# A change to a kernel

A Trainium2 kernel in raw Bass. Each change is traced through the code before it is run; then its result is given, and at the end why.

## The inputs

From the reference program:

~~~python
D_MODEL = 1024
BATCH = 1
SEQ = 512
DEPTH = 2
GRID_W = 64
CTX_LEN = 256
GROUP_W = D_MODEL // 4
D_MIX = 4 * GROUP_W
NA_HEADS = 4
NA_HD = GROUP_W // NA_HEADS
NA_KH = 8
NA_KW = 16
MLA_HEADS = 4
MLA_NOPE = 64
MLA_ROPE = 32
MLA_V = GROUP_W // MLA_HEADS
MLA_Q_RANK = 256
MLA_KV_RANK = 128
DIFF_HEADS = 4
DIFF_V = GROUP_W // DIFF_HEADS
DIFF_QK = DIFF_V // 2
SSD_D_INNER = GROUP_W
SSD_HD = 64
SSD_HEADS = SSD_D_INNER // SSD_HD
SSD_GROUPS = 2
SSD_STATE = 128
SSD_CONV = 5
SSD_CHUNK = 64
SSD_XBC = SSD_D_INNER + 2 * SSD_GROUPS * SSD_STATE
NA_IN = 3 * NA_HEADS * NA_HD
MLA_IN = MLA_Q_RANK + MLA_KV_RANK + MLA_ROPE
DIFF_IN = 2 * DIFF_HEADS * 2 * DIFF_QK + DIFF_HEADS * DIFF_V
SSD_IN = SSD_D_INNER + SSD_XBC + 2 * SSD_HEADS
N_IN = NA_IN + MLA_IN + DIFF_IN + SSD_IN
SPLIT_AT = [NA_IN, NA_IN + MLA_IN, NA_IN + MLA_IN + DIFF_IN]
ROPE_DIM = 32
ROPE_BASE = 10000.0
Q_BLOCK = 128
MOE_GROUPS = 4
MOE_EPG = 4
MOE_EXPERTS = MOE_GROUPS * MOE_EPG
MOE_TOP_K = 2
~~~

The reference program's inputs, by name, type and shape:

~~~text
x: float32 [1, 512, 1024]
c: float32 [1, 1024]
ctx: float32 [1, 256, 1024]
c_ctx: float32 [1024]
w_mod: float32 [2, 1024, 6144]
b_mod: float32 [2, 6144]
g_mix: float32 [2, 1024]
w_in: float32 [2, 1024, 2984]
w_out: float32 [2, 1024, 1024]
na_g_q: float32 [2, 64]
na_g_k: float32 [2, 64]
na_rel_bias: float32 [2, 4, 15, 31]
mla_g_qa: float32 [2, 256]
mla_w_qb: float32 [2, 256, 384]
mla_g_kva: float32 [2, 128]
mla_w_kvb: float32 [2, 128, 512]
mla_g_q: float32 [2, 96]
mla_g_k: float32 [2, 96]
diff_g_q: float32 [2, 32]
diff_g_k: float32 [2, 32]
diff_lambda: float32 [2, 4, 32]
diff_g_sub: float32 [2, 64]
ssd_conv_w: float32 [2, 5, 768]
ssd_conv_b: float32 [2, 768]
ssd_dt_bias: float32 [2, 2, 4]
ssd_a_log: float32 [2, 2, 4]
ssd_d: float32 [2, 2, 4]
ssd_g_norm: float32 [2, 256]
g_ffn: float32 [2, 1024]
moe_w_group: float32 [2, 1024, 4]
moe_b_group: float32 [2, 4]
moe_w_expert: float32 [2, 1024, 16]
moe_b_expert: float32 [2, 16]
moe_w_gate: float32 [2, 16, 1024, 512]
moe_w_up: float32 [2, 16, 1024, 512]
moe_w_down: float32 [2, 16, 512, 1024]
~~~

## The kernel

This version passes the check below. Parts that the changes do not touch are left out, as marked.

~~~python
from contextlib import ExitStack
import math
import numpy as np
import concourse.bass as bass
from concourse import mybir
ALU = mybir.AluOpType
ACT = mybir.ActivationFunctionType
AX = mybir.AxisListType
F32 = mybir.dt.float32
I32 = mybir.dt.int32
P = 128
D = 1024
# ... lines 13 to 18 left out
CT = CTX // P
# ... lines 20 to 118 left out
    for L in range(LAYERS):
# ... lines 120 to 146 left out
def build(nc, io, out):
    st = ExitStack()
    with st:
        sems = {}
        def S(name):
            if name not in sems:
                sems[name] = st.enter_context(nc.semaphore(name))
            return sems[name]
# ... lines 155 to 176 left out
        PS = st.enter_context(nc.psum_tensor("ps", [P, 8, 512], F32))
# ... lines 178 to 288 left out
        for L in range(LAYERS):
# ... lines 290 to 364 left out
        for L in range(LAYERS):
# ... lines 366 to 368 left out
        for L, dd, t in SU:
# ... lines 370 to 411 left out
        OT0 = [0, NT]
        OTN = [NT, NT - CT]
# ... lines 414 to 429 left out
        def ncol(L, kind, n=P):
# ... lines 431 to 524 left out
        def _(sp):
# ... lines 526 to 560 left out
            for L in range(LAYERS):
# ... lines 562 to 665 left out
                for q in range(2):
                    sp.wait_ge(S(f"f_out{q}"), 16 * (NT // 2 * L + OTN[L] // 2))
# ... lines 668 to 688 left out
        def _(pe):
# ... lines 690 to 978 left out
                    pe.wait_ge(S("xdt_done"), w + 1)
                    if w >= 1:
                        pe.wait_ge(S("state_done"), w)
                    if t in out_tiles(L):
                        pe.wait_ge(S("m_done"), YU[w] + 1)
                        if YU[w] >= 1:
                            pe.wait_ge(S("y_done"), YU[w])
                        x0 = xcol(t)
                        for h in range(HEADS):
                            pe.matmul(PS[:, 3, h * HD:(h + 1) * HD], Mb(w, h), xdt(w)[:, h * HD:(h + 1) * HD],
                                      start=True, stop=True)
                        for g in range(2):
                            last = pe.matmul(PS[:, 3, 256 + g * P:256 + (g + 1) * P], xbcT[:, 4 + g, x0:x0 + P],
                                             state(dd)[:, g * P:(g + 1) * P], start=True, stop=True)
                        last.then_inc(S("y_ps"), 1)
                    for g in range(2):
                        last = pe.matmul(PS[:, 6, g * P:(g + 1) * P], xB[:, t, 256 + g * P:256 + (g + 1) * P],
                                         xdte(w)[:, g * P:(g + 1) * P], start=True, stop=True)
                    last.then_inc(S("st_ps"), 1)
            def out_proj(L):
                for par in range(2):
                    pe.wait_ge(S(f"at_ev{par}"), slots_before(L, par))
                    pe.wait_ge(S(f"fin_ev{par}"), (FIN0[L] + len(FIN[L])) // 2)
                pe.wait_ge(S("wo_in"), 48 * (L + 1))
                for n in range(STEPS):
                    q, m = n // DC, n % DC
                    a, b = OUT_SEGS[L][q]
                    if n >= 2:
                        pe.wait_ge(S("op_ev"), STEPS * L + n - 1)
                    for c in range(DC):
                        last = pe.matmul(PS[:, 4 + n % 2, 0:b - a], wo(c, m), oT[:, c, a:b], start=(c == 0), stop=(c == DC - 1))
                    last.then_inc(S("op_ps"), 1)
                    if n >= 2:
                        mid_sums(L, n - 2)
                    if L == 0 and n in MOD_WITH_OUT:
                        i = MOD_WITH_OUT[n]
                        if i > MOD_P:
                            mod_columns(i - 1)
                        mod_job(i)
                if L == 0:
                    mod_columns(MOD_ROUTE - 1)
                mid_sums(L, STEPS - 2)
                logits(L, 0)
                mid_sums(L, STEPS - 1)
                logits(L, 1)
            def mid_sums(L, n):
                q, m = n // DC, n % DC
                a, b = OUT_SEGS[L][q]
                pe.wait_ge(S("sq_done"), sq_base(L, 1) + n + 1)
                pe.matmul(PS[:, 6 + q, 0:b - a], ones, sq2[:, n % 2, 0:b - a], start=(m == 0), stop=(m == DC - 1)
                          ).then_inc(S("sq_used"), 1)
            def logits(L, q):
                a, b = OUT_SEGS[L][q]
                pe.wait_ge(S("wr_in"), 32 * (L + 1))
                for c in range(DC):
                    pe.wait_ge(S("fT_ready"), STEPS * L + DC * q + c + 1)
                    g = c % 4
                    last = pe.matmul(PS[32 * g:32 * g + 32, 6 + q, 0:b - a], wr[:, c, :], aT[:, c, a:b], start=(c < 4), stop=(c >= 4),
                                     skip_group_check=True)
                last.then_inc(S("lgT_ps"), 1)
            def fill_clock(n):
                for _ in range(n):
                    pe.matmul(PS[:, 7, :], ident, K[:, C_ID:C_ID + 512], start=True, stop=True)
            def route_and_rows(L):
                tl = out_tiles(L)
                t0, T = tl[0], len(tl)
                pe.wait_ge(S("lgT_ev"), L + 1)
                for t in tl:
                    last = pe.matmul(PS[:, 4, t * 20:(t + 1) * 20], lgT[:, t * P:(t + 1) * P], K[:, C_SEL:C_SEL + 20], start=True, stop=True,
                                     skip_group_check=True)
                last.then_inc(S("lg_ps"), 1)
                for i, t in enumerate(tl):
                    if i == T - 2 + L:
                        fill_clock(3 * L)
                        ranks(L)
                    if i >= 2:
                        pe.wait_ge(S("ftok_a"), OT0[L] + i - 1)
                    for c in range(DC):
                        last = pe.transpose(PS[:, 2 * (i % 2) + c // 4, (c % 4) * P:(c % 4 + 1) * P],
                                            aT[:, c, t * P:(t + 1) * P], ident)
# ... lines 1059 to 1066 stand in the diff
                if L == LAYERS - 1:
                    for i, t in enumerate(tl[:2]):
                        residual_rows(i, t)
                    pe.wait_ge(S("ftok_a"), OT0[L] + T + 2)
                    for c in range(DC):
                        g = mod4[:, L, 40 + c, 0:1]
                        q = c // 2
                        last = pe.matmul(PS[32 * q:32 * q + 32, 2, (c % 2) * P:(c % 2 + 1) * P], bc(g, (0, 32)), ident,
                                         start=True, stop=True, skip_group_check=True)
                    last.then_inc(S("ftok_ps"), 1)
                if L == 0:
                    pe.wait_ge(S("ftok_a"), OT0[L] + T)
                    for i in range(MOD_ROUTE, MOD_LATE):
                        mod_job(i)
                if L == LAYERS - 1:
                    pe.wait_ge(S("gates_ready"), 1)
                    for i, t in enumerate(tl[2:], 2):
                        residual_rows(i, t)
                fill_clock(2 if L else 7)
                pe.wait_ge(S("oh_ready"), L + 1)
                jobs_ = [(k, t) for k in range(TOPK) for t in range(T)]
                for n_, (k, t) in enumerate(jobs_):
                    last = pe.matmul(PS[:, 6, 0:NBMAX], oh_row[:, k, t, :], oh_blk[:, k, t, :], start=(n_ == 0),
                                     stop=(n_ == len(jobs_) - 1))
                last.then_inc(S("slot_ps"), 1)
                if L == 0:
                    for i in range(MOD_ROUTE, MOD_LATE):
                        mod_columns(i)
                fill_clock(6)
            def ranks(L):
                t0, T = out_tiles(L)[0], OTN[L]
                pe.wait_ge(S("sel_done"), L + 1)
                pe.matmul(PS[:, 5, t0 * EXP:NT * EXP], triU, r_sel[:, t0:, :], start=True, stop=False, skip_group_check=True)
                pe.matmul(PS[:, 5, t0 * EXP:NT * EXP], ones, r_pre[:, 0:T, :], start=False, stop=True, skip_group_check=True)
                pe.matmul(PS[:, 5, NT * EXP:(NT + 1) * EXP], ones, r_pre[:, T, :], start=True, stop=True).then_inc(S("rank_ps"), 1)
# ... lines 1102 to 1108 stand in the diff
                    n = SUB * it[k][2]
                    pe.wait_ge(S(f"xg_in{item_par(L, k)}"), 16 * (parity_items(L, k) + 1))
                    if I0[L] + k > 0:
                        pe.wait_ge(S("xT_a"), I0[L] + k)
                        pe.wait_ge(S("xT_d"), I0[L] + k)
                    for c in range(DC):
                        last = pe.transpose(PS[:, c // 4, (c % 4) * P:(c % 4) * P + n], xg(item_par(L, k))[0:n, c * P:(c + 1) * P],
                                            ident[0:n, 0:n])
                    last.then_inc(S("xt_ps"), 1)
                def gate_up(g):
                    k, sub = SUBS[L][g]
                    r, part, _ = it[k]
                    if sub == 0:
                        pe.wait_ge(S("xT_a"), I0[L] + k + 1)
                        pe.wait_ge(S("xT_d"), I0[L] + k + 1)
                        if part == 0:
                            pe.wait_ge(S(f"gu_in{ring_e(L, r) % 3}"), 16 * slot_loads(3, L, r))
                    if g >= 2:
                        pe.wait_ge(S("h_done"), g0 + g - 1)
                    free = g0 + g in gu_free or g0 + g - 2 == wd_free
                    for c in range(DC):
                        for q in range(4):
                            a = c * P + sub * SUB
                            last = pe.matmul(PS[32 * q:32 * q + 32, 2 + g % 2, 0:2 * P], xT(item_par(L, k))[:, a:a + SUB],
                                             gate_up_cols(ring_e(L, r), c, q), start=(c == 0), stop=(c == DC - 1))
                            if free and c == 0 and q == 0:
                                last.then_inc(S("t_pe"), 1)
                    last.then_inc(S("gu_ps"), 1)
                def h_transpose(g):
                    pe.wait_ge(S("h_done"), g0 + g + 1)
                    if g >= 2:
                        pe.wait_ge(S("hT_ev"), g0 + g - 1)
                    pe.transpose(PS[:, 4 + 3 * (g % 2), 0:P], hid_g(g), ident).then_inc(S("ht_ps"), 1)
                def down(g):
                    k, sub = SUBS[L][g]
                    r, part, _ = it[k]
                    wd = down_w(ring_e(L, r))
                    pe.wait_ge(S("hT_ev"), g0 + g + 1)
                    if sub == 0 and part == 0:
                        pe.wait_ge(S(f"wd_in{ring_e(L, r) % 2}"), 16 * slot_loads(2, L, r))
                    if g >= 2:
                        pe.wait_ge(S("y_a"), g0 + g - 1)
                    for c in range(FC):
                        for q in range(4):
                            last = pe.matmul(PS[32 * q:32 * q + 32, 5 + g % 2, 0:2 * P], hidT_g(g)[:, c * SUB:(c + 1) * SUB],
                                             wd[:, c, q * 2 * P:(q + 1) * 2 * P], start=(c == 0), stop=(c == FC - 1))
                            if g == gt - 2 and g0 + g == wd_free and c == 0 and q == 0:
                                last.then_inc(S("t_pe"), 1)
                    last.then_inc(S("dn_ps"), 1)
                def run(a, ga, gb):
                    x_transposes(a)
                    for g in range(ga, gb):
                        gate_up(g)
                        k = next_item(L, g)
                        if k is not None and k != TAIL_I[L]:
                            x_transposes(k)
                        if g > ga:
                            h_transpose(g - 1)
                        if g > ga + 1:
                            down(g - 2)
                def last_ones(gb):
                    h_transpose(gb - 1)
                    down(gb - 2)
                    down(gb - 1)
                if L == 0:
                    pe.wait_ge(S("acol_ready"), 3)
                run(0, 0, gt)
                lo, n_tail = tail_range(pe, L)
                last_ones(gt)
                par, n, G = TAIL_I[L] % 2, TAIL_ROWS[L], TAIL_G[L]
                wd = down_w(TAIL_E[L])
                def tail_gate_up(s):
                    for c in range(DC):
                        for q in range(4):
                            a = c * P + s * SUB
                            last = pe.matmul(PS[32 * q:32 * q + 32, 2 + s % 2, 0:2 * P], xT(par)[:, a:a + SUB],
                                             gate_up_cols(TAIL_E[L], c, q), start=(c == 0), stop=(c == DC - 1))
                    last.then_inc(S("t_pe"), 1)
                def tail_h(s, i):
                    pe.wait_ge(S("t_dve"), tail_at(TAIL_DVE, L, lo, i, (2 + 2 * s)))
# ... lines 1189 to 1276 left out
        def _(act):
# ... lines 1278 to 1546 left out
            def rows_and_route(L):
                n = OTN[L]
                for i in range(n):
                    act.wait_ge(S("ftok_ps"), OT0[L] + i + 1)
                    if cnt2(L, i):
                        act.wait_ge(S(f"f_out{i % 2}"), 16 * cnt2(L, i))
                    act.activation(ftok[:, i % 2, :], PS[:, 2 * (i % 2):2 * (i % 2) + 2, :].rearrange("p b n -> p (b n)"),
                                   ACT.Copy).then_inc(S("ftok_a"), 1)
                    act.wait_ge(S("ftok_a"), OT0[L] + i + 1)
                    t = out_tiles(L)[i]
                    act.dma_start(dram["f_rows"][t * P:(t + 1) * P, :], ftok[:, i % 2, :]).then_inc(S(f"f_out{i % 2}"), 16)
                def residual_rows(i, t):
                    act.wait_ge(S("ftok_ps"), OT0[L] + OTN[L] + i + 1 + i // 2)
                    act.activation(residual(t), PS[:, 2 * (i % 2):2 * (i % 2) + 2, :].rearrange("p b (c n) -> p (b c) n", n=P),
                                   ACT.Copy).then_inc(S("ftok_a"), 1)
                if L == LAYERS - 1:
                    for i, t in enumerate(out_tiles(L)[:2]):
                        residual_rows(i, t)
                    act.wait_ge(S("ftok_ps"), OT0[L] + OTN[L] + 3)
                    act.activation(gate_sub, PS[:, 2, 0:2 * P], ACT.Copy).then_inc(S("gates_ready"), 1)
# ... lines 1567 to 1654 left out
        def _(dve):
# ... lines 1656 to 2083 left out
            def route(L):
                tl = out_tiles(L)
                t0, T = tl[0], len(tl)
# ... lines 2087 to 2091 left out
                link(dve.tensor_tensor(lg, PS[:, 4, t0 * 20:NT * 20].rearrange("p (t n) -> p t n", t=T),
                                       bc(row("moe_b_group"), (0, T), (1, 20)), ALU.add))
# ... lines 2094 to 2100 left out
                def first_max(v, w, mx, tmp, oh):
                    link(dve.tensor_reduce(mx, v, AX.X, ALU.max))
                    link(dve.tensor_tensor(tmp, v, bc(mx, (1, T), (0, w)), ALU.is_equal))
                    link(dve.tensor_tensor(tmp, tmp, bc(K[:, C_DEC:C_DEC + 1], (0, T), (1, w)), mul))
                    link(dve.tensor_reduce(s6(9), tmp, AX.X, ALU.max))
                    link(dve.tensor_tensor(oh, tmp, bc(s6(9), (1, T), (0, w)), ALU.is_equal))
# ... lines 2107 to 2111 left out
                dve.tensor_tensor(v24(120), g4, bc(s6(0), (1, T), (0, 4)), ALU.subtract)
                em = v96(228)
                em4 = em.rearrange("p t (g e) -> p t g e", g=GROUPS)
                ohg4 = bc(ohg, (4, T), (1, 4), (0, EPG))
                link(dve.tensor_tensor(em4, lg[:, :, 4:20].rearrange("p t (g e) -> p t g e", g=GROUPS), ohg4, mul))
                link(dve.tensor_scalar(v24(1988), ohg, -1.0, BIG, ALU.add, mul))
                link(dve.tensor_tensor(em4, em4, bc(v24(1988), (4, T), (1, 4), (0, EPG)), ALU.add))
# ... lines 2119 to 2123 left out
                for j in range(T):
                    last = dve.tensor_tensor(r_pre[:, j + 1, :], r_pre[:, j, :], r_sel[:, t0 + j, :], ALU.add)
                    if j < T - 1:
# ... lines 2127 to 2131 left out
                dve.tensor_copy(dm, PS[:, 5, t0 * EXP:NT * EXP].rearrange("p (t e) -> p t e", t=T))
# ... lines 2133 to 2169 left out
                link(dve.tensor_tensor(lt, dm, bc(cap, (0, T), (2, EXP)), ALU.is_le))
                link(dve.tensor_tensor(lt, lt, bc(nov, (0, T), (1, EXP)), mul))
                link(dve.tensor_tensor(lt, lt, bc(base2, (0, T), (1, EXP)), ALU.add))
# ... lines 2173 to 2178 left out
                ob, orow = oh_blk[:, :, 0:T, :], oh_row[:, :, 0:T, :]
                link(dve.tensor_copy(dest[:, :].rearrange("p (k t) -> p k t", k=TOPK)[:, :, t0:], dst))
                blocks_b = bc(K[:, C_BLK:C_BLK + 1], (0, TOPK), (0, T), (1, NBMAX))
                a = C_START + L * NBMAX
                link(dve.tensor_tensor(ob, bc(dst, (NT, TOPK), (1, T), (0, NBMAX)), bc(K[:, a:a + 1], (0, TOPK), (0, T), (1, NBMAX)), ALU.is_ge))
# ... lines 2184 to 2189 left out
                link(dve.tensor_tensor(ob, bc(blk, (NT, TOPK), (1, T), (0, NBMAX)), blocks_b, ALU.is_equal))
                link(dve.tensor_tensor(ob, ob, bc(K[:, C_TOK + t0:C_TOK + t0 + 1], (0, TOPK), (1, T), (0, NBMAX)), mul))
                dve.tensor_tensor(orow, bc(dst, (NT, TOPK), (1, T), (0, P)), bc(K[:, C_BLK:C_BLK + 1], (0, TOPK), (0, T), (1, P)),
# ... lines 2193 to 2206 left out
            def experts(L):
# ... lines 2208 to 2230 left out
                if L == LAYERS - 1:
                    dve.wait_ge(S("gates_ready"), 1)
# ... lines 2233 to 2325 left out
            for i, t in enumerate(out_tiles(1)):
                dve.wait_ge(S("ftok_a"), OT0[1] + OTN[1] + i + 1)
# ... lines 2328 to 2334 left out
        def _(pool):
            pool.memset(zt[:, :], 0.0).then_inc(S("zeros"), 1)
            for L in range(LAYERS):
# ... lines 2338 to 2349 left out
                for q in range(2):
                    pool.wait_ge(S(f"f_out{q}"), 16 * (NT // 2 * L + OTN[L] // 2))
# ... lines 2352 to 2387 left out
def kernel(**inputs):
# ... lines 2389 to 2409 left out
    for q, nm in enumerate(("mla_g_k", "mla_g_q")):
        gn[0:HD, :, q] = _np.asarray(inputs[nm])[:, 0:HD].T
    for q, nm in enumerate(("na_g_k", "na_g_q")):
        gn[:, :, 2 + q] = _np.tile(_np.asarray(inputs[nm]).T, (2, 1))
# ... lines 2414 to 2421 left out
~~~

## The check

Each version is built for the chip and then run in the instruction-level simulator with its race detector on. The run must end, and the outputs must be finite and agree with the reference within bounds. A version can fail by a data race, a semaphore race, a deadlock, NaN or inf, wrong values, a read of memory that it has not written, or a refusal by the build. The simulator fills memory that was never written with NaN and refuses most reads of bytes that still belong to an earlier tile.

## Change 1, to the kernel above

~~~diff
--- before.py
+++ after.py
@@ -1059,8 +1059,6 @@
                     last.then_inc(S("ftok_ps"), 1)
                 def residual_rows(i, t):
                     pe.wait_ge(S("ftok_a"), OT0[L] + T)
-                    if i:
-                        pe.wait_ge(S("ftok_a"), OT0[L] + T + i)
                     for c in range(DC):
                         last = pe.transpose(PS[:, 2 * (i % 2) + c // 4, (c % 4) * P:(c % 4 + 1) * P], residual(t)[:, c], ident)
                     last.then_inc(S("ftok_ps"), 1)
@@ -1102,7 +1100,7 @@
             def experts(L):
                 g0, it = G0[L], ITEMS[L]
                 if L == LAYERS - 1:
-                    pe.wait_ge(S("gates_ready"), 1)
+                    pe.wait_ge(S("ftok_a"), OT0[L] + 2 * OTN[L])
                 gu_free, wd_free = [subs_through(L, TAIL_E[L] - 3)], subs_through(L, TAIL_E[L] - 2)
                 gt = first_sub(L, TAIL_I[L]) if TAIL_I[L] < NI[L] else NS[L]
                 def x_transposes(k):
~~~

### Trace

1. Hunk by hunk.
 - Hunk 1 (`route_and_rows`, PE): `residual_rows` loses `if i: wait ftok_a >= OT0[L] + T + i`. It touches PSUM banks 0-3, `residual(t)`, and `ftok_a`/`ftok_ps`.
 - Hunk 2 (`experts`, PE, last layer): the wait on `gates_ready >= 1` becomes `ftok_a >= OT0[L] + 2 * OTN[L]`. It stands ahead of `x_transposes` (banks 0,1) and `gate_up` (banks 2,3).

2. Constants. SEQ 512 and CTX_LEN 256 give NT = 6 and CT = 2, in line with `v24` and `v96` (6×4, 6×16). So `OT0 = [0, 6]` and `OTN = [6, 4]`. `residual_rows` runs only for L = 1, with T = 4. Row copies leave `ftok_a` at 6 after layer 0 and at 10 after the layer 1 rows. Residual copies 0 to 3 then take it to 11, 12, 13 and 14.

3. The lost waits were 11 for i=1, 12 for i=2 and 13 for i=3. The remaining wait is 10 for each i. Each i writes banks `2 * (i % 2) + c // 4`: i=0 and i=2 use banks 0,1; i=1 and i=3 use banks 2,3.

4. Trip i=0: does it overwrite a row still being copied? The last two row copies (rows 2 and 3) read banks 0,1 and 2,3. `ftok_a >= 10` means that all four layer 1 copies have completed. Closed. Trip i=1 writes banks 2,3, whose last reader was row copy 3, counted as 10. ACT may at that moment read banks 0,1 for residual 0; these are different banks, and the Trainium skill's PSUM page puts the collision at the same bank and quadrant. Wait 11 was not needed for this.

5. Gate matmuls. They write bank 2 after `pe.wait_ge(S("ftok_a"), OT0[L] + T + 2)`, that is 12, so residual 1 has been read out of banks 2,3 and residual 0 out of banks 0,1. This line stays.

6. Trip i=2 comes after `pe.wait_ge(S("gates_ready"), 1)` and writes banks 0,1. Could residual 0 still be reading them? The retained wait for 12 on the same PE queue came earlier and covers 11. Closed. Trip i=3 writes banks 2,3. Residual 1 is covered by 12. The gate copy `act.activation(gate_sub, PS[:, 2, 0:2 * P], ...)` is covered by `gates_ready`. ACT may be reading residual 2 from banks 0,1 meanwhile, which is disjoint. Wait 13 protected only later writers of banks 0,1.

7. SBUF in place: ACT writes `residual(t)` while PE may now read the next tile's `residual`. Is the same tile safe? ACT waits on `ftok_ps` at `OT0 + OTN + i + 1 + i // 2`: 11, 12, 14, 15, with the gates at 13. PE increments in that same order: residuals 0 and 1 make 11 and 12, the gates 13, residuals 2 and 3 make 14 and 15. Each residual's increment is on its last transpose, and the Trainium skill says matmuls complete in program order. So each tile's read ends before its overwrite. Different tiles are addressed by different t; the definition of `residual` is left out.

8. Between i=3 and `experts`: `fill_clock` writes bank 7 and the slot matmuls bank 6. Neither touches banks 0-3, so the earlier arrival of PE matters nothing to them.

9. Hunk 2. `x_transposes(0)` writes banks 0,1 and must follow residual copy 2 (13). That came from the removed i=3 wait. The new value is 6 + 8 = 14, so copies 2 and 3 have both completed before the first transpose. `gate_up(0)` in bank 2 and `gate_up(1)` in bank 3 also follow copy 3. The dropped `gates_ready` wait is repeated nowhere in `experts`, but PE passed the same wait in `route_and_rows` ahead of i=2, and its value is not seen to be cleared.

10. Can 14 be reached? The final DVE loop waits for `ftok_a` up to 6 + 4 + 3 + 1 = 14, so passing code makes exactly that count. ACT's copy 3 needs `ftok_ps >= 15`, which PE raises before `experts`. The ACT lines that call `residual_rows` for i=2,3 are left out, so their place cannot be read. The old wait for 13 inside PE's i=3 shows that copy 2 ran without anything PE does later. A hang would need ACT to put a wait on expert work between copies 2 and 3, and no printed line suggests it.

11. Semaphore ordering: the printed increments of `ftok_a` are all ACT activations on one strict FIFO, and the wait is monotone, so no different increments can meet 14.

12. Weighing. The removed waits are covered by 10, 12 and `gates_ready`; the one real loss, copy 2 against the expert transposes into banks 0,1, is closed by the new wait for 14. That access is the riskiest. The remaining doubt is the unseen place of ACT copies 2 and 3. The forecast is that the version passes.

Verdict before the run: it passes the check (chance of passing: 93 in 100).

### Result

The version passed the check.

## Why change 1 passed

A near version failed with a data race:

~~~text
PsumBankConflict: PSUM bank conflict (core 0): PE WRITE(ps) and the earlier Activation READ(ps) both use PSUM bank 0, partitions 0-31, and nothing orders them: the earlier instruction is Activation instruction #1046 and engine PE is only synchronized with Activation instructions through #1045.
Prior Instruction I-14346 : ACT Activation wait:S[ftok_ps]>=14 out=[dt.float32@hT_set+512:[[6144, 128], [768, 8], [1, 128]]] in=[dt.float32@ps_set:[[4096, 128], [1, 1024]], 0, 1, 0] func=ActivationFunctionType.Copy  update:S[ftok_a]++1
[cut]
~~~

From that version to this one:

~~~diff
--- before.py
+++ after.py
@@ -1101,5 +1101,5 @@
                 g0, it = G0[L], ITEMS[L]
                 if L == LAYERS - 1:
-                    pe.wait_ge(S("gates_ready"), 1)
+                    pe.wait_ge(S("ftok_a"), OT0[L] + 2 * OTN[L])
                 gu_free, wd_free = [subs_through(L, TAIL_E[L] - 3)], subs_through(L, TAIL_E[L] - 2)
                 gt = first_sub(L, TAIL_I[L]) if TAIL_I[L] < NI[L] else NS[L]
~~~

The weak place is the first expert transposes. With `Trip i=3` no longer waiting for 13, nothing in `route_and_rows` makes PE wait for the copy of residual 2, which ACT reads from banks 0 and 1. `x_transposes(0)` writes exactly those banks through `PS[:, c // 4, ...]`. The line that keeps it right is `pe.wait_ge(S("ftok_a"), OT0[L] + 2 * OTN[L])`, which is 6 + 8 = 14, so copies 2 and 3 have both ended.

The near version kept `pe.wait_ge(S("gates_ready"), 1)` there. Its message names ACT instruction #1046, `wait:S[ftok_ps]>=14`: residual 2, since 6 + 4 + 2 + 1 + 1 = 14. PE was ordered only through #1045, likely the gate copy that raises `gates_ready`. The PE instruction is cut from the message; likely it is the first of `x_transposes(0)`.

The deciding rule, two engines on one bank and quadrant must be ordered, is in the PSUM page and in the message. Between residual trips the removed waits were spare: trips alternate bank pairs, and the waits for 10, 12 and `gates_ready` cover each reuse.

On a chip. No chip run of this version is shown, and a pass in the simulator leaves that open.

The trace in hindsight. The forecast was right. Step 9 decided it: the removed wait for 13 had guarded copy 2 against `x_transposes(0)`, and 14 replaces it. The near version's message confirms that pair from the ACT side. Recounted values 10, 12, 13, 14 and 15 hold. Step 10 rested on left-out ACT lines for the calls with i = 2 and 3, and Step 9's claim that the `gates_ready` wait is "repeated nowhere" in `experts` also rested partly on left-out lines. The run ending settles that 14 is reached; the message prints ACT waiting for `ftok_ps` 14.

To carry over. When waits inside a loop over alternating PSUM bank pairs are removed, check the first writer of each pair after the loop: the last trips' waits may be its only order against the final reads.
